# A change to a kernel

A Trainium2 kernel in raw Bass. Each change is traced through the code before it is run; then its result is given, and at the end why.

## The inputs

From the reference program:

~~~python
D_MODEL = 1024
BATCH = 1
SEQ = 256
DEPTH = 2
HEAD_DIM = 64
N_SB = 6
N_DSA = 6
N_IDX = 8
IDX_DIM = 64
TOPK_MAX = 256
N_HG = 4
HG_DK = 128
HG_DV = 64
D_FF = 4 * D_MODEL
ROPE_THETA = 500000.0
ROT_DIM = HEAD_DIM // 4
Q_BLOCK = 128
HG_CHUNK = 64
EPS = 1e-6
F_MIN = 1e-12
NEG = -1e30
W_SB = N_SB * HEAD_DIM
W_DSA = N_DSA * HEAD_DIM
W_HF = N_HG * HG_DK
W_HV = N_HG * HG_DV
IDX_SCALE = (IDX_DIM * N_IDX) ** -0.5
SPLITS = (W_SB, W_SB, W_SB,
          W_DSA, HEAD_DIM, HEAD_DIM,
          N_IDX * IDX_DIM, IDX_DIM, N_IDX,
          W_HF, W_HF, W_HV, W_HV,
          D_MODEL, D_MODEL, D_MODEL)
D_IN = sum(SPLITS)
N_MIXERS = 2
N_HY_LAYERS = (DEPTH + 1) // 2
N_AT_LAYERS = DEPTH // 2
D_MIX = D_MODEL
MEM_LEN = 256
MEM_HEADS = 4
D_MEM = MEM_HEADS * HEAD_DIM
D_MAIN = D_MIX - D_MEM
N_Q_HEADS = D_MAIN // HEAD_DIM
N_KV_HEADS = 4
GQA_GROUP = N_Q_HEADS // N_KV_HEADS
GRID_W = 64
ROPE_THETA_2 = 10000.0
ROPE_AXIS_DIM = HEAD_DIM // 2
HY_ORDER = 2
HY_SHORT = 3
def setup_inputs(seed=0):
    out = dict(first_inputs(seed))
    for name, value in second_inputs(seed + 1).items():
        if name != "x":
            out[name + "_2"] = value
    return out
def setup_inputs(seed=0):
    import zlib
    import numpy as np
    out = dict(_drawn_inputs(seed))
    spreads = {}
    factors = {'qn_dsa': 8.0,
     'kn_dsa': 8.0,
     'hgrn_lb': 3.936,
     'hgrn_onorm': 5.246,
     'ffn_norm_g_2': 3.47,
     'mem_norm_g_2': 8.0,
     'final_norm_g_2': 2.868,
     'hy_filt_b1_2': 5.543,
     'hy_filt_b2_2': 7.032,
     'hy_filt_freq_2': 8.0,
     'at_q_norm_g_2': 8.0,
     'at_k_norm_g_2': 8.0}
    for name, (base, spread) in spreads.items():
        noise = np.random.default_rng([zlib.crc32(name.encode()), seed]).standard_normal(out[name].shape)
        drawn = base * np.exp(spread * noise) if base else spread * noise
        out[name] = __import__('jax').numpy.asarray(drawn.astype(out[name].dtype))
    for name, factor in factors.items():
        out[name] = (out[name] * factor).astype(out[name].dtype)
    return out
~~~

## The kernel

This version passes the check below. Parts that the changes do not touch are left out, as marked.

~~~python
import math
from contextlib import ExitStack, contextmanager
import numpy as np
import concourse.bass as bass
from concourse import mybir
F32 = mybir.dt.float32
I32 = mybir.dt.int32
ALU = mybir.AluOpType
ACT = mybir.ActivationFunctionType
AX = mybir.AxisListType.X
P = 128
T = 256
NT = T // P
D = 1024
ND = D // P
DEPTH = 2
HD = 64
EPS = 1e-6
NEG = -1e30
N_SB = N_DSA = 6
N_IDX = 8
K_TOP = min(256, T // 4)
N_HG = 4
HG_DK = 128
D_FF = 4 * D
ROT = HD // 4
F_MIN = 1e-12
IDX_SCALE = (HD * N_IDX) ** -0.5
C_SQ, C_SK, C_SV = 0, 384, 768
C_DSA = 1152
W_DSA = 384 + 64 + 64 + 512 + 64 + 8
C_HQ = C_DSA + W_DSA
C_HI = C_HQ + 1024
C_GATE = C_HI + 512
D_IN = C_GATE + 3 * D
NBLK = 17
HG_LEVELS = (128, 64, 32, 16, 8, 4, 2, 1)
MASKED = (16, 8, 4, 2, 1, 0)
D_MAIN = 768
NM = D_MAIN // P
N_QH, N_KV, N_MEM = 12, 4, 4
N_EXP = 16
CAP = 2 * T // N_EXP
E_FF = 768
N_FEAT = 33
FILT = 64
ORD = 2
NC2 = ORD * D_MAIN
SLOTS = 6
SLOT = 3072
TINY = -3.0e38
class Signal:
    def __init__(self, prog, name, start=0):
        self.prog, self.name, self.count = prog, name, start
        self.sem = prog.nc.alloc_semaphore(name)
        prog.signals.append(self)
    def mark(self):
        return Mark(self, self.count, self.prog.loop)
class Mark:
    def __init__(self, signal, count, loop):
        self.signal, self.count, self.loop = signal, count, loop
    def value(self):
        loop = self.loop
        if loop is None:
            return self.count
        per = loop.per.get(self.signal.name, 0)
        if loop.closed:
            return self.count + (loop.n - 1) * per
        return loop.reg * per + self.count if per else self.count
class Loop:
    def __init__(self, name, n, per):
        self.name, self.n, self.per, self.closed, self.reg = name, n, per, False, None
class Engine:
    def __init__(self, prog, eng, name):
        self.prog, self.eng, self.name = prog, eng, name
        self.sig = Signal(prog, "s_" + name)
        self.seen = {}
    def __call__(self, *marks):
        for m in marks:
            if m is None:
                continue
# ... lines 82 to 90 left out
    def done(self, inst, signal=None):
        s = signal or self.sig
        inst.then_inc(s.sem, 1)
        s.count += 1
        return s.mark()
    @property
    def last(self):
        return self.sig.mark()
class Program:
    def __init__(self, nc, per_iteration):
# ... lines 101 to 111 left out
        self.ring = nc.alloc_sbuf_tensor("ring", [P, SLOTS, SLOT], F32)
        self.units = self.units_used = 0
        self.psum = nc.alloc_psum_tensor("psum", [P, 4, 2, 512], F32)
        self.free_marks = [[] for _ in range(4)]
        self.free_order = [0, 1, 2, 3]
    def meet(self):
        marks = [e.sig.mark() for e in self.engines] + [self.used.mark()]
        for e in self.engines:
            e(*[m for m in marks if m.count])
        self.free_marks = [[] for _ in range(4)]
    @contextmanager
    def loop_of(self, name, n):
        loop = Loop(name, n, self.per_iteration.get(name, {}))
        start = {s.name: s.count for s in self.signals}
        with self.nc.Fori(0, n) as i:
            loop.reg = i
            self.loop = loop
            self.meet()
            yield i
        self.loop = None
        gave = {s.name: s.count - start.get(s.name, 0) for s in self.signals}
        gave = {k: v for k, v in gave.items() if v}
        if name in self.per_iteration:
            assert gave == self.per_iteration[name]
        self.per_iteration[name] = gave
        loop.per, loop.closed = gave, True
        for s in self.signals:
            s.count += (n - 1) * gave.get(s.name, 0)
        self.units_used += (n - 1) * gave.get("used", 0)
    def dma(self, engine, name, pairs, *after):
        s = Signal(self, f"in_{name}")
        engine(*after)
        for to, of in pairs:
            engine.eng.dma_start(to, of).then_inc(s.sem, 16)
            s.count += 16
        return s.mark()
    def unit(self, src, rows, cols):
        slot = self.units % SLOTS
        need = Mark(self.used, self.units_used + 1, self.loop)
        self.sp(need)
        s = self.landed[slot]
        view = self.ring[:, slot, 0:rows * cols].rearrange("p (c n) -> p c n", c=rows)
        self.nc.sync.dma_start(view, src.rearrange("(c p) n -> p c n", p=P)).then_inc(s.sem, 16)
        s.count += 16
        self.units += 1
        self.units_used += 1
        return view, s.mark()
    def take(self):
        i = self.free_order.pop(0)
        self.pe(*self.free_marks[i])
        return i, self.psum[:, i, :, :]
    def give(self, i, *marks):
        self.free_marks[i] = list(marks)
        self.free_order.append(i)
class Kernel:
    def __init__(self, nc, per_iteration, ins, consts, out, probe=None):
        self.nc, self.ins, self.c, self.out = nc, ins, consts, out
        self.prog = Program(nc, per_iteration)
        p = self.prog
        self.PE, self.A, self.V, self.G = p.pe, p.act, p.dve, p.pool
        self.probes = probe
        self.room, self.names = ExitStack(), {}
    def probe(self, name, ap, *after):
        if self.probes is not None:
            o = self.nc.dram_tensor("dbg_" + name, tuple(ap.shape), F32, kind="ExternalOutput").ap()
            self.probes.append("dbg_" + name)
            m = self.prog.dma(self.G, "dbg_" + name, [(o, ap)], *after)
            self.G(m)
    def sb(self, name, shape, dt=F32):
        self.names[name] = self.names.get(name, 0) + 1
        name += f"_{self.names[name]}" if self.names[name] > 1 else ""
        return self.room.enter_context(self.nc.sbuf_tensor(name, shape, dt))
    def flat(self, t):
        return t[:, :, :].rearrange("p a b -> p (a b)")
    @contextmanager
    def scope(self):
        outer = self.room
        with ExitStack() as self.room:
            yield
            self.prog.meet()
        self.room = outer
    def rstd(self, ss, n, out, after):
        V, A = self.V, self.A
        V(after)
        m = V.done(V.eng.tensor_scalar(out, ss, 1.0 / n, EPS, ALU.mult, ALU.add))
        A(m)
        m = A.done(A.eng.activation(out, out, ACT.Sqrt))
        V(m)
        return V.done(V.eng.reciprocal(out, out))
    def normed_rows(self, x, xn, *after):
        V, A = self.V, self.A
        A(*after)
        V(*after)
        for tt in range(NT):
# ... lines 206 to 213 left out
    def turned(self, xn, xT, gain, *after):
        PE, A, V, p = self.PE, self.A, self.V, self.prog
        PE(*after, self.m_ident)
        marks = []
        for c in range(0, ND, 4):
            i, ps = p.take()
# ... lines 220 to 226 left out
            for k in range(4):
                o, s = xT[:, c + k, :], ps[:, k // 2, (k % 2) * T:(k % 2) * T + T]
                g = gain[:, c + k:c + k + 1]
                if k // 2:
                    a = A.done(A.eng.activation(o, s, ACT.Copy, scale=g))
                else:
                    v = V.done(V.eng.tensor_scalar(o, s, g, None, ALU.mult))
            p.give(i, a, v)
            marks = [a, v]
        return marks
    def unit(self, src, rows, cols):
        u, m = self.prog.unit(src, rows, cols)
        self.PE(m)
        return u
    def project_T(self, src, xT, cols, evacuate):
        PE, p = self.PE, self.prog
        u = self.unit(src, ND, cols)
        n = cols // P
        i, ps = p.take()
# ... lines 246 to 252 left out
        p.give(i, *evacuate(n, flat, m))
    def project(self, src, xT, cols, evacuate):
        PE, p = self.PE, self.prog
        u = self.unit(src, ND, cols)
        i, ps = p.take()
        for tt in range(NT):
            for d in range(ND):
                last = PE.eng.matmul(ps[:, tt, 0:cols], xT[:, d, tt * P:(tt + 1) * P], u[:, d, :],
                                     start=d == 0, stop=d == ND - 1)
        m = PE.done(last, p.used)
        p.give(i, *evacuate(ps[:, :, 0:cols], m))
    def copy_to(self, dst, engine=None, scale=None):
        at = [0]
        def evacuate(n, ps, m):
            o = dst[:, at[0]:at[0] + n, :]
            at[0] += n
            return [self.copy(o, ps, m, engine, scale)]
        return evacuate
    def copy(self, o, i, m, engine=None, scale=None):
        engine = engine or self.A
        engine(m)
        if engine is self.A:
            r = engine.done(engine.eng.activation(o, i, ACT.Copy, scale=1.0 if scale is None else scale))
        elif scale is None:
            r = engine.done(engine.eng.tensor_copy(o, i))
        else:
            r = engine.done(engine.eng.tensor_scalar(o, i, scale, None, ALU.mult))
        self.m_copy = r
        return r
    def accumulate(self, srcs, lhsT, x, after):
        PE, V, p = self.PE, self.V, self.prog
# ... lines 284 to 287 left out
        k, nk = 0, sum(r for _, r in srcs)
        for src, rows in srcs:
            u = self.unit(src, rows, D)
            for r in range(rows):
                for tt in range(NT):
# ... lines 293 to 298 left out
        V(m)
        marks = []
        for tt in range(NT):
            marks.append(V.done(V.eng.tensor_tensor(x[:, tt, :], x[:, tt, :],
                                                    pair[tt].rearrange("p a b -> p (a b)"), ALU.add)))
        p.give(i, marks[0])
        p.give(j, marks[1])
        return marks
    def row_panels(self, w, n):
        out, at = [], 0
        while at < n:
            r = min(3, n - at)
            out.append((w[at * P:(at + r) * P, :], r))
            at += r
        return out
    def setup(self):
        p, c, ins, sb = self.prog, self.c, self.ins, self.sb
        PE, A, V, G = self.PE, self.A, self.V, self.G
# ... lines 317 to 326 left out
        for name in ("norm_mix", "norm_mlp", "hgrn_lb", "mix_norm_g_2", "ffn_norm_g_2", "mem_norm_g_2"):
            a = ins[name]
            n = math.prod(a.shape) // P
            flat = a.rearrange("a (b p) -> (a b) p", p=P) if len(a.shape) == 2 else a.rearrange("(b p) -> b p", p=P)
            rows.append((at, n, flat))
            self.col[name] = at
# ... lines 333 to 351 left out
    def gains(self, name, l=0):
        at = self.col[name] + l * ND
        return self.par[:, 0, at:at + ND]
    def block1_memory(self):
        sb, p, c, A, G = self.sb, self.prog, self.c, self.A, self.G
# ... lines 357 to 364 left out
        self.rot = self.dT[:, 0:4, 0:NBLK * 8]
        self.score = sb("score", [P, NT, T])
        self.work = sb("work", [P, NT, T])
        self.top8 = sb("top8", [P, NT, 8])
        self.small = sb("small", [P, 64])
        self.big1 = self.xn[:, :, :].rearrange("p a (b t) -> p (a b) t", t=T)[:, 0:6, :]
        self.big2 = sb("big2", [P, 6, T])
        self.hqT = sb("hqT", [P, N_HG, T])
        self.hkT = sb("hkT", [P, N_HG, T])
        self.hbT = sb("hbT", [P, N_HG, T])
        self.hw = self.gate[:, 3 * ND:3 * ND + N_HG, :]
        self.hw2 = self.gate[:, 3 * ND + N_HG:4 * ND, :]
        self.hvg = sb("hvg", [P, NT, 512])
        self.att = sb("att", [P, N_HG, 384])
        self.ones = sb("ones", [P, T])
        self.negu = sb("negu", [P, P])
        self.negone = sb("negone", [P, P])
        self.strict = sb("strict", [P, P])
        self.lvl = sb("lvl", [P, len(MASKED), 32])
        self.rc = sb("rc", [P, NT, NBLK * 8])
        self.rsn = sb("rsn", [P, NT, NBLK * 8])
        self.m_c1 = p.dma(G, "consts1", [
            (self.negu[:, :], c["negu"]), (self.strict[:, :], c["strict"]),
            (self.lvl[:, :, :], c["levels"]), (self.rc[:, :, :], c["dsa_cos"]),
            (self.rsn[:, :, :], c["dsa_sin"])])
        V = self.V
        V.done(V.eng.memset(self.negone[:, :], -1.0))
        V.done(V.eng.memset(self.ones[:, :], 1.0))
        self.m_set1 = V.done(V.eng.memset(self.att[:, :, :], 0.0))
        self.gcur = sb("gcur", [P, 2 * ND])
        self.lb = sb("lb", [P, DEPTH, N_HG])
        self.lbc = sb("lbc", [P, 2, N_HG])
        self.qkg = sb("qkg", [P, 2, HD])
        self.og = sb("og", [P, 1])
        at = self.col["hgrn_lb"]
        a = [self.par[:, 0, at + l * N_HG:at + (l + 1) * N_HG] for l in range(DEPTH)]
        s = self.small
        V(self.m_par)
        V.done(V.eng.tensor_tensor(s[:, 0:4], a[0], a[1], ALU.max))
        V(V.last)
        V.done(V.eng.tensor_tensor(s[:, 4:8], a[0], s[:, 0:4], ALU.subtract))
        m = V.done(V.eng.tensor_tensor(s[:, 8:12], a[1], s[:, 0:4], ALU.subtract))
        A(m)
        m = A.done(A.eng.activation(s[:, 4:12], s[:, 4:12], ACT.Exp))
        V(m)
        V.done(V.eng.tensor_tensor(s[:, 12:16], s[:, 4:8], s[:, 8:12], ALU.add))
        V(V.last)
        V.done(V.eng.reciprocal(s[:, 12:16], s[:, 12:16]))
        V(V.last)
        V.done(V.eng.tensor_tensor(s[:, 4:8], s[:, 4:8], s[:, 12:16], ALU.mult))
        V.done(V.eng.tensor_tensor(s[:, 8:12], s[:, 8:12], s[:, 12:16], ALU.mult))
        V(V.last)
        V.done(V.eng.tensor_tensor(s[:, 16:20], s[:, 4:8], s[:, 8:12], ALU.add))
        V.done(V.eng.tensor_tensor(self.lb[:, 0, :], s[:, 4:8], s[:, 4:8], ALU.subtract))
        V(V.last)
        V.done(V.eng.tensor_tensor(self.lb[:, 1, :], s[:, 16:20], s[:, 4:8], ALU.subtract))
    def layer_vectors(self, l):
        p, V, G, ins = self.prog, self.V, self.G, self.ins
        par, ds = self.par, bass.ds
        qk = [(self.qkg[:, k, :], ins[n][ds(l, 1), :].broadcast_to((P, HD)))
              for k, n in enumerate(("qn_dsa", "kn_dsa"))]
        og = [(self.og[h * HD:(h + 1) * HD, :], ins["hgrn_onorm"][ds(l, 1), :].rearrange("a d -> d a"))
              for h in range(2)]
        self.m_lv = p.dma(G, "layer_vectors", qk + og)
        V.done(V.eng.tensor_copy(self.gcur[:, 0:ND], par[:, 0, ds(self.col["norm_mix"] + l * ND, ND)]))
        V.done(V.eng.tensor_copy(self.gcur[:, ND:], par[:, 0, ds(self.col["norm_mlp"] + l * ND, ND)]))
        V.done(V.eng.tensor_copy(self.lbc[:, 0, :], self.lb[:, ds(l, 1), :].rearrange("p a b -> p (a b)")))
        V(V.last)
        self.m_cur = V.done(V.eng.tensor_scalar(self.lbc[:, 1, :], self.lbc[:, 0, :], -1.0, 1.0, ALU.mult, ALU.add))
    def sb_scores(self, c):
        PE, A, V, p = self.PE, self.A, self.V, self.prog
        PE(self.m_sqk)
        i, ps = p.take()
        for h in range(2):
            r = slice(h * HD, (h + 1) * HD)
            PE.eng.matmul(ps[:, h, 0:T], self.skT[r, c, 0:P], self.sqT[r, c, :], start=True,
                          stop=False, skip_group_check=True)
            last = PE.eng.matmul(ps[:, h, T:T + P], self.skT[r, c, P:T], self.sqT[r, c, P:T],
                                 start=False, stop=False, skip_group_check=True)
        m = PE.done(last)
        z = ps[:, :, 0:384]
        e = self.big1[:, 3 * (c % 2):3 * (c % 2) + 3, :].rearrange("p a b -> p (a b)").rearrange("p (h n) -> p h n", h=2)
        A(m, self.sb_free[c % 2])
        for f, src, kw in ((ACT.Abs, z, {}), (ACT.Exp, e, {"scale": -1.0}), (ACT.Ln, e, {"bias": 1.0})):
            m = A.done(A.eng.activation(e, src, f, **kw))
            A(m)
        V(m, self.m_c1)
        V.done(V.eng.scalar_tensor_tensor(out=e, in0=z, scalar=0.0, in1=e, op0=ALU.max, op1=ALU.add))
        V(V.last)
        for h in range(2):
            d = e[:, h, :].rearrange("p (a b) -> p a b", a=3)[:, 0:3:2, :]
            m = V.done(V.eng.tensor_tensor(d, d, self.strict[:, :].unsqueeze(1).broadcast_to((P, 2, P)),
                                           ALU.mult))
        self.sb_state[c] = (i, ps, e, m)
    def sb_weights(self, c):
        PE, A, G = self.PE, self.A, self.G
        i, ps, e, m = self.sb_state[c]
        PE(m, self.m_set1)
        for h in range(2):
            PE.eng.matmul(ps[:, h, 0:384], self.negu[:, :], e[:, h, :], start=False, stop=False,
                          skip_group_check=True)
            last = PE.eng.matmul(ps[:, h, P:T], self.negone[:, :], e[:, h, T:384], start=False,
                                 stop=True, skip_group_check=True)
        m = PE.done(last)
        A(m)
        m = A.done(A.eng.activation(e, ps[:, :, 0:384], ACT.Exp))
        self.prog.give(i, m)
        G(m)
        for h in range(2):
            d = e[:, h, :].rearrange("p (a b) -> p a b", a=3)[:, 0:3:2, :]
            m = G.done(G.eng.affine_select(out=d, in_=d, compare_op=ALU.is_gt, fill=0.0, base=0,
                                           pattern=[[0, 2], [1, P]], channel_multiplier=-1))
        self.sb_state[c] = (e, m)
    def sb_values(self, c, sb_oT):
        PE, p = self.PE, self.prog
        e, m = self.sb_state[c]
        PE(m, self.m_sv)
        i, ps = p.take()
        for h in range(2):
            o, f = slice(h * HD, (h + 1) * HD), slice((2 * c + h) * HD, (2 * c + h + 1) * HD)
            PE.eng.matmul(ps[o, h, 0:T], self.sv[:, 0, f], e[:, h, 0:T], start=True, stop=False,
                          skip_group_check=True)
            last = PE.eng.matmul(ps[o, h, P:T], self.sv[:, 1, f], e[:, h, T:384], start=False,
                                 stop=True, skip_group_check=True)
        m = PE.done(last)
        self.sb_free[c % 2] = m
        for h in range(2):
            o = slice(h * HD, (h + 1) * HD)
            m = self.copy(sb_oT[o, c, :], ps[o, h, 0:T], m, self.V)
        p.give(i, m)
        return m
    def branch(self, k, w, nrow, oT, after):
        PE, V, G, p = self.PE, self.V, self.G, self.prog
        PE(*after)
        u = self.unit(w, nrow, D)
        for f in range(0, ND, 4):
            i, ps = p.take()
            for q in range(4):
                for r in range(nrow):
                    last = PE.eng.matmul(ps[:, q // 2, (q % 2) * T:(q % 2) * T + T],
                                         u[:, r, (f + q) * P:(f + q + 1) * P], oT[:, r, :],
                                         start=r == 0, stop=r == nrow - 1)
            m = PE.done(last, p.used if f + 4 == ND else None)
            V(m, self.m_gate)
            y = ps.rearrange("p a (b t) -> p (a b) t", t=T)
            g = self.gate[:, k * ND + f:k * ND + f + 4, :]
            if k == 0:
                m = V.done(V.eng.tensor_tensor(self.mixT[:, f:f + 4, :], y, g, ALU.mult))
            else:
                m = V.done(V.eng.tensor_tensor(g, y, g, ALU.mult))
                G(m, self.m_mix.get(f))
                m2 = self.m_mix[f] = G.done(G.eng.tensor_tensor(self.mixT[:, f:f + 4, :], self.mixT[:, f:f + 4, :], g, ALU.add))
            p.give(i, m)
        return m if k == 0 else m2
    def dsa_rows(self):
        V, G = self.V, self.G
# ... lines 521 to 526 left out
        V(V.last)
        m = V.done(V.eng.tensor_reduce(self.small[:, 0:14], sq.rearrange("p (x e) -> p x e", e=HD), AX, ALU.add))
        m = self.rstd(self.small[:, 0:14], HD, self.small[:, 16:30], m)
        V(m)
        r = self.small[:, 16:30].rearrange("p (a h) -> p a h", a=2)
        for tt in range(NT):
            V.done(V.eng.tensor_tensor(qk[:, tt], qk[:, tt], r[:, tt].unsqueeze(2).broadcast_to((P, 7, HD)), ALU.mult))
        V(V.last)
        for tt in range(NT):
# ... lines 536 to 542 left out
        for tt in range(NT):
# ... lines 544 to 551 left out
            V.done(V.eng.tensor_tensor(x1, t[0], t[1], ALU.subtract))
            m = V.done(V.eng.tensor_tensor(x2, t[2], t[3], ALU.add))
            V(m)
        dup = sq[:, 0:512].rearrange("p (a k h e) -> p a k h e", a=2, k=2, h=2)
        for tt in range(NT):
# ... lines 557 to 560 left out
    def dsa_turn(self):
        PE, p, d = self.PE, self.prog, self.dsa
        PE(self.m_rows)
        dup = self.dup
        def src(j, tt):
            if j < 3:
                return d[:, tt, j * P:(j + 1) * P]
            if j in (3, 8):
                return dup[:, tt, 0 if j == 3 else 1].rearrange("p h e -> p (h e)")
            return d[:, tt, 512 + (j - 4) * P:512 + (j - 3) * P]
        order = [4, 5, 6, 7, 8, 0, 1, 2, 3]
        for g in range(0, 9, 4):
            js = order[g:g + 4]
            i, ps = p.take()
            for q, j in enumerate(js):
                for tt in range(NT):
                    last = PE.eng.transpose(ps[:, q // 2, (q % 2) * T + tt * P:(q % 2) * T + tt * P + P],
                                            src(j, tt), self.ident[:, :])
            m = PE.done(last)
            flat = ps.rearrange("p a (b t) -> p (a b) t", t=T)
# ... lines 581 to 589 left out
        self.m_dT = done[-1]
    def dsa_index(self, tt):
        PE, A, V, G, p = self.PE, self.A, self.V, self.G, self.prog
        n = (tt + 1) * P
        PE(self.m_dT)
        sc = self.score[:, tt, 0:n]
        hs = 4 if tt else 8
        first = True
        for h0 in range(0, N_IDX, hs):
            i, ps = p.take()
            for j in range(h0, h0 + hs):
                r = slice((j % 2) * HD, (j % 2 + 1) * HD)
                k = (j - h0) // 2
                last = PE.eng.matmul(ps[:, j % 2, k * n:(k + 1) * n],
                                     self.dT[r, 4 + j // 2, tt * P:(tt + 1) * P], self.dT[r, 8, 0:n],
                                     start=True, stop=True)
            m = PE.done(last)
            rel = self.big1[:, 0:4, :].rearrange("p a b -> p (a b)")
            A(m, self.m_rel)
            m = A.done(A.eng.activation(rel, ps.rearrange("p a b -> p (a b)"), ACT.Relu))
            p.give(i, m)
            V(m)
            for j in range(h0, h0 + hs):
                k = (j % 2) * (hs // 2) + (j - h0) // 2
                w = self.dsa[:, tt, 1088 + j:1089 + j]
                if first:
                    m = V.done(V.eng.tensor_scalar(sc, rel[:, k * n:(k + 1) * n], w, None, ALU.mult))
                else:
                    V(m)
                    m = V.done(V.eng.scalar_tensor_tensor(out=sc, in0=rel[:, k * n:(k + 1) * n], scalar=w, in1=sc,
                                                          op0=ALU.mult, op1=ALU.add))
                first = False
            self.m_rel = m
        G(m)
        self.m_sc[tt] = G.done(G.eng.affine_select(out=sc, in_=sc, compare_op=ALU.is_ge, fill=NEG, base=tt * P,
                                                   pattern=[[-1, n]], channel_multiplier=1))
    def dsa_select(self):
        V = self.V
        V(*self.m_sc)
        for r in range(K_TOP // 8):
            for tt in range(NT):
                n = (tt + 1) * P
                src = self.score if r == 0 else self.work
                V(self.m_mr[tt])
                self.m_mr[tt] = V.done(V.eng.max(out=self.top8[:, tt, :], in_=src[:, tt, 0:n]))
            for tt in range(NT):
                n = (tt + 1) * P
                src = self.score if r == 0 else self.work
                V(self.m_mr[tt])
                self.m_mr[tt] = V.done(V.eng.match_replace(
                    out=self.work[:, tt, 0:n], in_to_replace=self.top8[:, tt, :],
                    in_values=src[:, tt, 0:n], imm_value=TINY))
        for tt in range(NT):
            n = (tt + 1) * P
            w, s = self.work[:, tt, 0:n], self.score[:, tt, 0:n]
            V(self.m_mr[tt])
            V.done(V.eng.tensor_scalar(w, w, 2 * NEG, None, ALU.is_lt))
            V(V.last)
            V.done(V.eng.scalar_tensor_tensor(out=w, in0=s, scalar=0.5 * NEG, in1=w, op0=ALU.is_gt, op1=ALU.mult))
            V(V.last)
            m = V.done(V.eng.tensor_scalar(w, w, -NEG, NEG, ALU.mult, ALU.add))
        self.m_bias = m
    def dsa_attend(self, tt):
        PE, A, V, p = self.PE, self.A, self.V, self.prog
        n = (tt + 1) * P
        bias = self.work[:, tt, 0:n]
        lg = self.big1[:, :, 0:n] if tt else self.big1[:, 0:3, :].rearrange("p a (b n) -> p (a b) n", n=P)
        slots = [0, 2, 1, 3, 4, 5] if tt else [0, 2, 4, 1, 3, 5]
        PE(self.m_dT)
        V(self.m_bias, self.m_lg)
        for group in ([[0, 2, 1, 3], [4, 5]] if tt else [[0, 2, 4, 1, 3, 5]]):
            i, ps = p.take()
            k = len(group) // 2
            for q, h in enumerate(group):
                r = slice((h % 2) * HD, (h % 2 + 1) * HD)
                last = PE.eng.matmul(ps[:, h % 2, (q % k) * n:(q % k + 1) * n],
                                     self.dT[r, h // 2, tt * P:(tt + 1) * P], self.dT[r, 3, 0:n], start=True, stop=True)
            m = PE.done(last)
            V(m)
            for b in range(2):
                s0 = slots.index(group[b * k])
                m = V.done(V.eng.scalar_tensor_tensor(
                    out=lg[:, s0:s0 + k, :], in0=ps[:, b, 0:k * n].rearrange("p (a n) -> p a n", n=n),
                    scalar=HD ** -0.5, in1=bias.unsqueeze(1).broadcast_to((P, k, n)), op0=ALU.mult, op1=ALU.add))
            p.give(i, m)
        V(V.last)
        s = self.small
        V.done(V.eng.tensor_reduce(s[:, 32:38], lg, AX, ALU.max))
        V(V.last)
        m = V.done(V.eng.tensor_scalar(s[:, 32:38], s[:, 32:38], -1.0, None, ALU.mult))
# ... lines 680 to 711 left out
    def ptv(self, kt):
        return self.big2[:, 3 * kt:3 * kt + 3, :].rearrange("p a b -> p (a b)").rearrange("p (h n) -> p h n", h=2)
    def hg_gates(self):
        A, V = self.A, self.V
        q, k, b = self.hqT, self.hkT, self.hbT
        V(self.m_hf)
        for h in range(N_HG):
            m = V.done(V.eng.tensor_scalar(b[:, h, :], k[:, h, :], self.lbc[:, 1, h:h + 1], self.lbc[:, 0, h:h + 1],
                                           ALU.mult, ALU.add))
        V(m)
        V.done(V.eng.tensor_scalar(k[:, :, :], b[:, :, :], -1.0, 1.0, ALU.mult, ALU.add))
        m = V.done(V.eng.tensor_scalar(self.hw[:, :, :], b[:, :, :], F_MIN, None, ALU.max))
        A(m)
        m = A.done(A.eng.activation(self.hw[:, :, :], self.hw[:, :, :], ACT.Ln))
        V(m, self.m_set1)
        for h in range(N_HG):
            m = V.done(V.eng.tensor_tensor_scan(b[:, h, :], self.ones[:, :], self.hw[:, h, :], 0.0, ALU.mult, ALU.add))
        self.m_b = m
    def hg_level(self, m_, w, free):
        A, V = self.A, self.V
        def halves(t):
            v = t[:, :, :].rearrange("p h t -> p (h t)").rearrange("p (n a m) -> p n a m", a=2, m=m_)
            return v[:, :, 0, :], v[:, :, 1, :]
# ... lines 735 to 746 left out
    def hg_big(self):
        PE, V, p = self.PE, self.V, self.prog
        for m_ in HG_LEVELS[:3]:
# ... lines 750 to 754 left out
            for s0 in range(0, T, 2 * m_):
                st, r = s0 // P, s0 % P
                t0 = s0 + m_
                col = t0 if st == 0 else T + t0 - P
                for h in range(N_HG):
                    last = PE.eng.matmul(ps[r:r + m_, st, h * P:h * P + m_], w[:, h, s0:s0 + m_], w[:, h, t0:t0 + m_],
# ... lines 761 to 769 left out
    def hg_small(self):
        PE, V, p = self.PE, self.V, self.prog
        part = self.gatebuf
        for g in range(0, len(MASKED), 3):
            i, ps = p.take()
            j = None
            for q, m_ in enumerate(MASKED[g:g + 3]):
                if m_:
# ... lines 778 to 781 left out
                    lw = rw = w
                else:
                    lw, rw = self.hkT, self.hqT
                    PE(self.m_b, self.m_hq)
                if q == 2:
                    j, ps2 = p.take()
                bank = ps[:, q, :] if q < 2 else ps2[:, 0, :]
                for h in range(N_HG):
                    for blk in range(T // 32):
# ... lines 791 to 806 left out
        for lv in range(1, len(MASKED)):
            V.done(V.eng.tensor_tensor(part[:, 0, 0:256], part[:, 0, 0:256], part[:, lv, 0:256], ALU.add))
            V(V.last)
        for r in range(4):
            q = slice(32 * r, 32 * r + 32)
            for st in range(2):
                col = 32 * r + (T if st else 0)
                m = V.done(V.eng.tensor_copy(self.att[q, :, col:col + 32],
                                             part[q, 0, 0:256].rearrange("p (h a t) -> p h a t", a=2, t=32)[:, :, st, :]))
        self.m_att = m
    def hg_out(self):
        PE, A, V, p = self.PE, self.A, self.V, self.prog
        PE(self.m_att, self.m_hvg)
        i, ps = p.take()
        for tt in range(NT):
            for h in range(N_HG):
                for kt in range(tt + 1):
                    col = tt * P if kt == 0 else T
                    last = PE.eng.matmul(ps[:, tt, h * HD:(h + 1) * HD], self.att[:, h, col:col + P],
                                         self.hvg[:, kt, h * HD:(h + 1) * HD], start=kt == 0, stop=kt == tt)
# ... lines 827 to 833 left out
        s = self.small
        m = V.done(V.eng.tensor_reduce(s[:, 48:56], sq.rearrange("p a (h e) -> p (a h) e", e=HD), AX, ALU.add))
        m = self.rstd(s[:, 48:56], HD, s[:, 56:64], m)
        V(m)
# ... lines 838 to 847 left out
        m = self.copy(self.hg_oT[:, :, :].rearrange("p a b -> p (a b)"), ps[:, 0, :], m, self.A, scale=self.og[:, 0:1])
        p.give(i, m)
        return m
    def mlp(self, l, ds):
        A, V, G, p, ins = self.A, self.V, self.G, self.prog, self.ins
        xn = self.normed_rows(self.x, self.xn, *self.m_xs)
        ready = self.turned(self.xn, self.xT, self.gcur[:, ND:], *xn)
        self.PE(*ready)
        hid, at = self.gate, [0]
        self.hid_marks = []
        def evacuate(n, ps, m):
            o = hid[:, at[0]:at[0] + n, :]
            at[0] += n
            A(m)
            m = A.done(A.eng.activation(o, ps, ACT.Relu))
            V(m)
            self.hid_marks.append(V.done(V.eng.tensor_tensor(o, o, o, ALU.mult)))
            return [m]
        w = ins["w_up"][ds(l, 1), :, :].rearrange("a d n -> (a d) n")
        for c in range(0, D_FF, 384):
            n = min(384, D_FF - c)
            self.project_T(w[:, c:c + n], self.xT, n, evacuate)
        w = ins["w_down"][ds(l, 1), :, :].rearrange("a d n -> (a d) n")
        self.m_xs = self.accumulate(self.row_panels(w, D_FF // P), hid, self.x, [self.hid_marks[-1]])
    def block1(self):
        p, ins, A, V, PE = self.prog, self.ins, self.A, self.V, self.PE
        self.block1_memory()
        self.gatebuf = self.mixT[:, 0:len(MASKED), :]
        self.hg_oT = self.skT[:, 0:2, :]
        self.dsa_oT = self.sqT[:, :, :]
        A(self.m_x)
        V(self.m_x)
        ds = bass.ds
        with p.loop_of("layers", DEPTH) as l:
            self.sb_state, self.sb_free = {}, [None, None]
            self.hw_free = [None, None]
            self.m_sc, self.m_mr = [None] * NT, [None] * NT
            self.m_rel = self.m_lg = self.m_pt = None
            self.m_mix = {}
            self.layer_vectors(l)
            xn = self.normed_rows(self.x, self.xn)
            V(self.m_cur)
            A(self.m_cur)
            ready = self.turned(self.xn, self.xT, self.gcur[:, 0:ND], *xn)
            PE(*ready)
            w = ins["w_in"][ds(l, 1), :, :].rearrange("a d n -> (a d) n")
            xT = self.xT
            self.project_T(w[:, C_SQ:C_SQ + 384], xT, 384, self.copy_to(self.sqT, scale=HD ** -0.5))
            self.project_T(w[:, C_SK:C_SK + 384], xT, 384, self.copy_to(self.skT))
            self.m_sqk = self.m_copy
            def evac(dst):
                def f(ps, m):
                    self.m_ev = self.copy(dst, ps, m)
                    return [self.m_ev]
                return f
            self.project(w[:, C_SV:C_SV + 384], xT, 384, evac(self.sv[:, :, :]))
            self.m_sv = self.m_ev
            self.sb_scores(0)
            for c in range(0, W_DSA, 384):
                n = min(384, W_DSA - c)
                self.project(w[:, C_DSA + c:C_DSA + c + n], xT, n, evac(self.dsa[:, :, c:c + n]))
                if c == 0:
                    self.sb_weights(0)
                    self.sb_scores(1)
                elif c == 384:
                    self.sb_values(0, self.oT)
                    self.sb_weights(1)
            self.m_dsa = self.m_ev
            self.sb_scores(2)
            self.sb_values(1, self.oT)
            self.dsa_rows()
            at = [0]
            def hqf(n, ps, m):
# ... lines 921 to 924 left out
                for k, j in enumerate(js):
                    dst = (self.hqT if j < N_HG else self.hkT)[:, j % N_HG, :]
                    self.m_hf = A.done(A.eng.activation(dst, ps[:, k, :], ACT.Sigmoid))
                for k, j in enumerate(js):
# ... lines 929 to 942 left out
            def silu_hg(ps, m):
                A(m)
                V(m)
                a = A.done(A.eng.activation(self.hvg[:, :, 256:512], ps, ACT.Sigmoid))
                V(a)
                self.m_hvg = V.done(V.eng.tensor_tensor(self.hvg[:, :, 256:512], ps, self.hvg[:, :, 256:512], ALU.mult))
                return [self.m_hvg]
# ... lines 950 to 955 left out
            def gates(n, ps, m):
                A(m)
                o = self.gate[:, gate_at[0]:gate_at[0] + n, :]
                gate_at[0] += n
                self.m_gate = A.done(A.eng.activation(o, ps, ACT.Sigmoid))
                return [self.m_gate]
            def gate_unit(k):
                c, n = ((0, 384), (384, 384), (768, 256))[k % 3]
                c += C_GATE + (k // 3) * D
                self.project_T(w[:, c:c + n], xT, n, gates)
# ... lines 966 to 984 left out
    def block2_memory(self):
        sb, p, ins, c = self.sb, self.prog, self.ins, self.c
        G, V, PE = self.G, self.V, self.PE
# ... lines 988 to 1000 left out
        p, ins, A, V, PE = self.prog, self.ins, self.A, self.V, self.PE
# ... lines 1002 to 1013 left out
    def attend_scores(self, k, tt, qT, kT, scale):
        PE, A, V, p = self.PE, self.A, self.V, self.prog
# ... lines 1016 to 1022 left out
        mx, sm = s[:, 8 * k:8 * k + 4], s[:, 16 + 8 * k:20 + 8 * k]
        V.done(V.eng.tensor_reduce(mx, ps.rearrange("p a (b n) -> p (a b) n", n=T), AX, ALU.max))
        V(V.last)
        m = V.done(V.eng.tensor_scalar(mx, mx, -scale, None, ALU.mult))
# ... lines 1027 to 1036 left out
        PE, A, V, p = self.PE, self.A, self.V, self.prog
# ... lines 1038 to 1064 left out
    def attend(self, jobs):
        out, held = [], None
        for n, job in enumerate(jobs + [None]):
            new = None
            if job:
                tt, qT, kT, v, oT = job
                new = (n % 2, tt, v, oT, self.attend_scores(n % 2, tt, qT, kT, HD ** -0.5))
            if held:
                out = self.attend_values(*held)
            held = new
        return out
    def half(self, h):
        return slice((h % 2) * HD, (h % 2 + 1) * HD)
    def cross_jobs(self, i):
        return [(tt, lambda h: self.cqT[self.half(h), h // 2, :],
                 lambda h: self.mkT[self.half(h), i, h // 2, :],
                 lambda kt, h: self.mv[:, i, kt, h * HD:(h + 1) * HD], self.mainT[:, NM:NM + 2, :])
                for tt in range(NT)]
    def sine(self, ps, bias, freq, h, tmp, m):
        A, V = self.A, self.V
        big = 1.5 * 2.0 ** 23
        hi = 6.28125
        V(m)
        V.done(V.eng.tensor_scalar(h, ps, bias, freq, ALU.add, ALU.mult))
        V(V.last)
        V.done(V.eng.tensor_scalar(tmp, h, 1 / (2 * math.pi), big, ALU.mult, ALU.add))
        V(V.last)
        V.done(V.eng.tensor_scalar(tmp, tmp, big, None, ALU.subtract))
        for part in (hi, 2 * math.pi - hi):
            V(V.last)
            V.done(V.eng.scalar_tensor_tensor(out=h, in0=tmp, scalar=-part, in1=h, op0=ALU.mult, op1=ALU.add))
        V(V.last)
        lim = 3.1415925
        m = V.done(V.eng.tensor_scalar(h, h, lim, -lim, ALU.min, ALU.max))
        A(m)
        return A.done(A.eng.activation(h, h, ACT.Sin))
    def hyena_filters(self):
        p, ins, c, sb = self.prog, self.ins, self.c, self.sb
        PE, A, V, G = self.PE, self.A, self.V, self.G
        with self.scope():
# ... lines 1105 to 1128 left out
            V(m)
            for w, src, b, dst in ((w1, featsT, 0, h1), (w2, h1, 1, h2)):
                i, ps = p.take()
                m = PE.done(PE.eng.matmul(ps[0:FILT, 0, 0:T], w[:, :], src[:, :], start=True, stop=True))
                m = self.sine(ps[0:FILT, 0, 0:T], vec[:, b:b + 1], vec[:, 2:3], dst[:, :], tmp[:, :], m)
                p.give(i, m)
# ... lines 1135 to 1137 left out
            for o in range(ORD):
                for q in range(2):
# ... lines 1140 to 1159 left out
                    V(m)
                    m = V.done(V.eng.tensor_scalar(rn[:, :], ps[:, 0, 0:384], 1e-6, None, ALU.add))
                    p.give(i, m)
                    V(m)
                    V.done(V.eng.reciprocal(rn[:, :], rn[:, :]))
                    V.done(V.eng.tensor_tensor(hs[:, :, blk], taps[:, :, 0, :], taps[:, :, 1, :], ALU.add))
                    m_taps = V.done(V.eng.tensor_tensor(hd[:, :, blk], taps[:, :, 0, :], taps[:, :, 1, :], ALU.subtract))
                    V(m_taps)
# ... lines 1168 to 1170 left out
            V(m)
            m = V.done(V.eng.tensor_tensor(hs[0:1, 0, :], hs[0:1, 0, :], skip, ALU.add))
            PE(m)
            for fc in range(4):
                src = hs if fc < 2 else hd
                for q in range(0, 4, 2):
                    i, ps = p.take()
                    for b in range(2):
                        for tt in range(NT):
                            last = PE.eng.matmul(ps[:, b, 0:384], self.dft[:, tt, fc * P:(fc + 1) * P],
                                                 src[:, tt, (q + b) * 384:(q + b + 1) * 384], start=tt == 0, stop=tt == 1)
                    m = PE.done(last)
                    o = self.spec[:, fc, q * 384:(q + 2) * 384].rearrange("p (b n) -> p b n", b=2)
                    m = self.copy(o, ps[:, :, 0:384], m, A if q else V)
                    p.give(i, m)
            V(*[e.last for e in (A, V)])
# ... lines 1187 to 1199 left out
    def spectrum(self, z, zf, m):
        PE, A, V, p = self.PE, self.A, self.V, self.prog
        PE(*m)
        marks = []
        for fc in range(4):
            i, ps = p.take()
# ... lines 1206 to 1211 left out
            p.give(i, m)
            marks.append(m)
        return marks
    def filtered(self, o, zf, pf, tmp, marks):
        V, G = self.V, self.G
        k = slice(o * D_MAIN, (o + 1) * D_MAIN)
        sp = self.spec
        V(*marks)
        G(*marks)
        G(V.last)
        mg = [G.done(G.eng.tensor_tensor(tmp[:, f, :], zf[:, 2 + f, :], sp[:, 2 + f, k], ALU.mult)) for f in range(2)]
# ... lines 1223 to 1229 left out
        V(V.last)
        return V.done(V.eng.tensor_tensor(pf[1], pf[1], tmp, ALU.add))
    def hyena(self):
        p, ins, sb = self.prog, self.ins, self.sb
        PE, A, V, G = self.PE, self.A, self.V, self.G
        NU = 3 * NM
        with self.scope():
# ... lines 1237 to 1254 left out
            def streams(c0):
                def f(n, ps, m):
# ... lines 1257 to 1261 left out
                    for j in (1, 2):
                        for k in range(c0, c0 + n):
                            V(V.last)
                            uc_marks[k] = V.done(V.eng.scalar_tensor_tensor(
                                out=ucT[:, k, :], in0=uT[:, k, j:j + T], scalar=sw[:, j * NU + k:j * NU + k + 1],
                                in1=ucT[:, k, :], op0=ALU.mult, op1=ALU.add))
                    return [m]
                return f
# ... lines 1270 to 1326 left out
    def gqa(self):
        p, ins, sb = self.prog, self.ins, self.sb
        PE, A, V, G = self.PE, self.A, self.V, self.G
        NH = N_QH + N_KV
        W = (NH + N_KV) * HD
        with self.scope():
# ... lines 1333 to 1353 left out
            V(m_qkv, m_in)
            marks = []
            for tt in range(NT):
                x = qkv[:, tt, 0:NH * HD]
# ... lines 1358 to 1361 left out
                V(V.last)
                m = V.done(V.eng.tensor_reduce(self.st[:, 32:48], sq.rearrange("p (h e) -> p h e", e=HD), AX, ALU.add))
                m = self.rstd(self.st[:, 32:48], HD, self.st[:, 48:64], m)
                V(m)
# ... lines 1366 to 1378 left out
                V.done(V.eng.tensor_tensor(v[:, 0], t[0], t[1], ALU.subtract))
                V.done(V.eng.tensor_tensor(v[:, 1], t[2], t[3], ALU.add))
                V(V.last)
                marks.append(V.done(V.eng.tensor_copy(dup[:, tt], x3[:, N_QH:NH].unsqueeze(2).broadcast_to((P, N_KV, 2, HD)))))
            PE(*marks)
            srcs = [lambda tt, c=c: qkv[:, tt, c * P:(c + 1) * P] for c in range(NM)]
            srcs += [lambda tt, c=c: dup[:, tt, c].rearrange("p a b -> p (a b)") for c in range(N_KV)]
            dst = [qT[:, c, :] for c in range(NM)] + [kT[:, c, :] for c in range(N_KV)]
            for g, n in ((0, 4), (4, 2), (6, 4)):
# ... lines 1388 to 1391 left out
                m = PE.done(last)
                o = qT[:, g:g + n, :] if g < NM else kT[:, g - NM:g - NM + n, :]
                m = self.copy(o, ps.rearrange("p a (b t) -> p (a b) t", t=T)[:, 0:n, :], m)
                p.give(i, m)
# ... lines 1396 to 1403 left out
    def experts(self, i):
        p, ins, sb = self.prog, self.ins, self.sb
        PE, A, V, G = self.PE, self.A, self.V, self.G
        NG = N_EXP // 4
        with self.scope():
            aff = sb("aff", [P, NT, N_EXP])
            affT = sb("affT", [N_EXP, T])
            work = sb("work2", [N_EXP, T])
            slot = sb("slot", [N_EXP, T])
            ones = sb("ones3", [N_EXP, T])
            top8 = sb("top8b", [N_EXP, 8])
            slots = sb("slots", [P, NT, N_EXP])
            pick = sb("pick", [P, NT, N_EXP * CAP])
# ... lines 1417 to 1440 left out
            lg = ps[:, 0, 0:NT * N_EXP].rearrange("p (a e) -> p a e", a=NT)
            V.done(V.eng.tensor_reduce(s[:, 0:NT], lg, AX, ALU.max))
            V(V.last)
            m = V.done(V.eng.tensor_tensor(af, lg, s[:, 0:NT].unsqueeze(2).broadcast_to((P, NT, N_EXP)), ALU.subtract))
# ... lines 1445 to 1447 left out
            V(m)
            V.done(V.eng.tensor_reduce(s[:, 4:4 + NT], af, AX, ALU.add))
            V(V.last)
            V.done(V.eng.reciprocal(s[:, 4:4 + NT], s[:, 4:4 + NT]))
# ... lines 1452 to 1461 left out
            for r in range(CAP // 8):
                src = affT if r == 0 else work
                V(V.last)
                V.done(V.eng.max(out=top8[:, :], in_=src[:, :]))
# ... lines 1466 to 1502 left out
    def expert_group(self, i, g, ds, pick, pick_g, shareT, share_g, xgT, sig, hid, hidT, y, gain):
        p, ins = self.prog, self.ins
        PE, A, V = self.PE, self.A, self.V
# ... lines 1506 to 1524 left out
        ky, py = p.take()
# ... lines 1526 to 1578 left out
        for tt in range(NT):
# ... lines 1580 to 1587 left out
    def block2(self):
        self.block2_memory()
        self.memory_kv()
        self.hyena()
        self.experts(0)
        self.gqa()
        self.experts(1)
    def finish(self):
        p, V, A = self.prog, self.V, self.A
# ... lines 1597 to 1610 left out
    def run(self):
        self.setup()
        with self.scope():
            self.block1()
        self.block2()
        self.finish()
        self.room.close()
_DRAM_CONSTS = ("ident", "negu", "strict", "levels", "dsa_cos", "dsa_sin")
def constants():
# ... lines 1620 to 1637 left out
    cos, sin = (np.tile(g(ang.astype(np.float64))[:, None, :], (1, NBLK, 1)) for g in (np.cos, np.sin))
# ... lines 1639 to 1659 left out
    pos = np.stack([np.repeat(np.arange(T // 64), 64), np.tile(np.arange(64), T // 64)], 1).astype(f)
# ... lines 1661 to 1665 left out
OUT = "out_0_dram"
def build(new_bass, arrays):
    per_iteration = {}
    for _ in range(2):
        nc = new_bass()
        aps = {n: nc.dram_tensor(n, a.shape, F32, kind="ExternalInput").ap() for n, a in arrays.items()}
        ins = {n[3:]: a for n, a in aps.items() if n.startswith("in_")}
        consts = {n[6:]: a for n, a in aps.items() if n.startswith("const_")}
        out = nc.dram_tensor(OUT, (1, T, D), F32, kind="ExternalOutput").ap()
        Kernel(nc, per_iteration, ins, consts, out).run()
    return nc
def kernel(**inputs):
    import concourse.bacc as bacc
    from concourse.bass_utils import run_bass_kernel_spmd
    arrays = {f"in_{n}": np.ascontiguousarray(a) for n, a in inputs.items()}
    arrays |= {f"const_{n}": a for n, a in constants().items()}
    nc = build(lambda: bacc.Bacc("TRN2", target_bir_lowering=False, num_devices=1), arrays)
    r = run_bass_kernel_spmd(nc, [arrays], core_ids=[0])
    return r.results[0][OUT]
~~~

## The check

Each version is built for the chip and then run in the instruction-level simulator with its race detector on. The run must end, and the outputs must be finite and agree with the reference within bounds. A version can fail by a data race, a semaphore race, a deadlock, NaN or inf, wrong values, a read of memory that it has not written, or a refusal by the build. The simulator fills memory that was never written with NaN and refuses most reads of bytes that still belong to an earlier tile.

## Change 1, to the kernel above

~~~diff
--- before.py
+++ after.py
@@ -396,6 +396,8 @@
         self.lbc = sb("lbc", [P, 2, N_HG])
         self.qkg = sb("qkg", [P, 2, HD])
         self.og = sb("og", [P, 1])
+        self.idle = sb("idle", [P, 1])
+        self.m_idle = G.done(G.eng.memset(self.idle[:, :], 0.0))
         at = self.col["hgrn_lb"]
         a = [self.par[:, 0, at + l * N_HG:at + (l + 1) * N_HG] for l in range(DEPTH)]
         s = self.small
@@ -431,6 +433,10 @@
         V.done(V.eng.tensor_copy(self.lbc[:, 0, :], self.lb[:, ds(l, 1), :].rearrange("p a b -> p (a b)")))
         V(V.last)
         self.m_cur = V.done(V.eng.tensor_scalar(self.lbc[:, 1, :], self.lbc[:, 0, :], -1.0, 1.0, ALU.mult, ALU.add))
+    def held_back(self, t, *marks):
+        G = self.G
+        G(*marks, self.m_idle)
+        self.m_idle = G.done(G.eng.tensor_tensor(t, t, t, ALU.max))
     def sb_scores(self, c):
         PE, A, V, p = self.PE, self.A, self.V, self.prog
         PE(self.m_sqk)
@@ -469,7 +475,7 @@
         A(m)
         m = A.done(A.eng.activation(e, ps[:, :, 0:384], ACT.Exp))
         self.prog.give(i, m)
-        G(m)
+        self.held_back(self.idle[:, :], m)
         for h in range(2):
             d = e[:, h, :].rearrange("p (a b) -> p a b", a=3)[:, 0:3:2, :]
             m = G.done(G.eng.affine_select(out=d, in_=d, compare_op=ALU.is_gt, fill=0.0, base=0,
@@ -620,29 +626,33 @@
                                                           op0=ALU.mult, op1=ALU.add))
                 first = False
             self.m_rel = m
-        G(m)
+        self.held_back(self.idle[:, :], m)
         self.m_sc[tt] = G.done(G.eng.affine_select(out=sc, in_=sc, compare_op=ALU.is_ge, fill=NEG, base=tt * P,
                                                    pattern=[[-1, n]], channel_multiplier=1))
     def dsa_select(self):
         V = self.V
+        step = self.topk_step
+        V.eng.sem_clear(step)
         V(*self.m_sc)
+        V.done(V.eng.tensor_copy(self.top8[:, 0, 0:1], self.score[:, 0, 0:1]))
+        n_step = 0
         for r in range(K_TOP // 8):
+            src = self.score if r == 0 else self.work
+            for tt in range(NT):
+                if r:
+                    V.eng.wait_ge(step, n_step - 1)
+                V.eng.max(out=self.top8[:, tt, :], in_=src[:, tt, 0:(tt + 1) * P]).then_inc(step, 1)
+                n_step += 1
             for tt in range(NT):
                 n = (tt + 1) * P
-                src = self.score if r == 0 else self.work
-                V(self.m_mr[tt])
-                self.m_mr[tt] = V.done(V.eng.max(out=self.top8[:, tt, :], in_=src[:, tt, 0:n]))
-            for tt in range(NT):
-                n = (tt + 1) * P
-                src = self.score if r == 0 else self.work
-                V(self.m_mr[tt])
-                self.m_mr[tt] = V.done(V.eng.match_replace(
-                    out=self.work[:, tt, 0:n], in_to_replace=self.top8[:, tt, :],
-                    in_values=src[:, tt, 0:n], imm_value=TINY))
+                V.eng.wait_ge(step, n_step - 1)
+                V.eng.match_replace(out=self.work[:, tt, 0:n], in_to_replace=self.top8[:, tt, :],
+                                    in_values=src[:, tt, 0:n], imm_value=TINY).then_inc(step, 1)
+                n_step += 1
+        V.eng.wait_ge(step, n_step)
         for tt in range(NT):
             n = (tt + 1) * P
             w, s = self.work[:, tt, 0:n], self.score[:, tt, 0:n]
-            V(self.m_mr[tt])
             V.done(V.eng.tensor_scalar(w, w, 2 * NEG, None, ALU.is_lt))
             V(V.last)
             V.done(V.eng.scalar_tensor_tensor(out=w, in0=s, scalar=0.5 * NEG, in1=w, op0=ALU.is_gt, op1=ALU.mult))
@@ -878,10 +888,11 @@
         A(self.m_x)
         V(self.m_x)
         ds = bass.ds
+        self.topk_step = p.nc.alloc_semaphore("topk_step")
         with p.loop_of("layers", DEPTH) as l:
             self.sb_state, self.sb_free = {}, [None, None]
             self.hw_free = [None, None]
-            self.m_sc, self.m_mr = [None] * NT, [None] * NT
+            self.m_sc = [None] * NT
             self.m_rel = self.m_lg = self.m_pt = None
             self.m_mix = {}
             self.layer_vectors(l)
~~~

### Trace

1. The diff, in order.
- `block1_memory`: new SBUF tensor `idle` [P, 1], a Pool memset, and mark `m_idle`.
- `held_back`: a Pool wait on the given marks and `m_idle`, then an in-place Pool `tensor_tensor` max and a new `m_idle`.
- `sb_weights` and `dsa_index`: `G(m)` becomes `held_back(self.idle[:, :], m)` ahead of `affine_select`.
- `dsa_select`: a raw semaphore `step`, cleared by Vector; an added `tensor_copy` from `score[:, 0, 0:1]` to `top8[:, 0, 0:1]`; max and match_replace increment `step` and wait on it; the `m_mr` waits are gone.
- `block1`: `topk_step` is allocated before the loop and `m_mr` initialisation is removed.

2. Space and operand legality of `idle`. It needs 4 bytes per partition of payload. The total cannot be formed from the printed lines, and the growth is small. Both inputs and the output of the Pool max are SBUF fp32, with no PSUM operand. The memset writes all 128 rows before the first read, and `G(*marks, self.m_idle)` waits for it.

3. Is `m_idle` right across the loop? The mark taken in `block1_memory` has `loop` None, so its value is a plain count already reached on both trips. On trip 0 the first `held_back` waits for the memset. On trip 1 the same instruction follows trip 0's last `held_back`, whose result that constant does not cover. `loop_of` calls `self.meet()` at the head of each trip, and that waits on every engine's signal, Pool's own included. Later calls chain through the new mark. Order holds.

4. Do the added Pool increments upset loop counts? `loop_of` measures `gave` in the first build and asserts equality in the second. `build` starts with an empty `per_iteration` and both passes trace the same code, so both give the same larger count. `topk_step` is not in `p.signals`, and its values never enter that arithmetic.

5. Is the Activation or Vector result still awaited before `affine_select`? `held_back` passes `m` to `G`, and the select sits behind it on the Pool queue. In `sb_weights` the select edits `e` after the Exp; in `dsa_index` it edits `sc` after the last Vector multiply-add. Neither uses `idle`. The old wait survives.

6. Values of `step`, with K_TOP = min(256, 64) = 64, so 8 rounds of 4 increments, 32 in all.
- r = 0: max0 raises 1 and max1 raises 2, neither with a step wait. mr0 has n_step = 2 and waits for 1 (max0). mr1 has n_step = 3 and waits for 2 (max1).
- r = 1: max0 has n_step = 4 and waits for 3, so mr0 is done; max1 waits for 4, mr1 done; mr0 waits for 5; mr1 waits for 6.
- r = 4: n_step starts at 16; the four waits are 15, 16, 17, 18.
- r = 7: n_step starts at 28; waits are 27, 28, 29, 30. The final wait is for 32.
Every value is reached by earlier instructions, so nothing hangs.

7. Can another increment meet those waits early? Only Vector instructions raise `step`, and the Trainium skill's TensorE page calls the Vector queue strict FIFO. Value 3 therefore stands for max0, max1 and mr0. The read of `work[:, 0]` by the next max0 and its overwrite of `top8[:, 0, :]` are both behind mr0. For tt = 1 the same holds at value 4. At r = 0 match_replace reads `score`, while later rounds read `work`, as before.

8. The clear. Trip 0 clears a fresh semaphore. On trip 1, trip 0's `V.eng.wait_ge(step, n_step)` has already seen 32, so no increment is pending, and clear and waits share one engine's program. The new increments are issued after the clear. No semaphore race shows.

9. Removed waits and later readers. The tail lost `V(self.m_mr[tt])`, but `wait_ge(step, 32)` precedes both `tensor_scalar` calls on `work`. Later V marks come after that wait, so other engines that wait on them also inherit the top-k work.

10. The added copy and its neighbours. Before it stands `V(*self.m_sc)`, which closes the read of `score[:, 0, 0:1]` against Pool's select. After it comes, for r = 0, `if r:` false, so there is no wait, then `V.eng.max(out=self.top8[:, 0, :], ...)`. The copy writes element 0 of `top8[:, 0, :]`, and max0 writes elements 0 to 7: the same 4 bytes in each of 128 partitions. Does any line order the two writes? The copy increments `s.sem` of Vector's own signal through `V.done`, while `step` counts only max and match_replace. mr0's wait for 1 comes after the conflicting write. No `V(V.last)` stands between.

11. Is queue order enough? The skill's VectorE page says the DRAIN is a start-to-start gap, not a data-visibility fence, and measures stale same-engine reads without a semaphore. It speaks of read-after-write; on write-after-write the Trainium skill does not say. FIFO issue cannot itself be cited as landing order. Elsewhere the kernel waits on Vector itself where buffers are reused: `V(m)` at the end of the `dsa_rows` trip and `V(m_taps)` in `hyena_filters`. That agrees with a detector that wants such pairs ordered, without proving it. Numerically, if the writes land in order, max0 overwrites the copied value and the result is unchanged.

12. Remaining places. `top8` on trip 1 is separated from trip 0 by `meet`. No remaining printed line reads `m_mr`; parts of `dsa_attend` and `block1` are left out. The copy is legal: SBUF fp32 to SBUF fp32, same quadrant.

13. Weighing. The counts, the clear, the Pool chain and the removed waits all close. The one open pair is `tensor_copy` into `top8[:, 0, 0:1]` followed at once by max into `top8[:, 0, :]`, two Vector writes to the same bytes with no semaphore between. It is met on the first trip and on every schedule. The forecast is a data race report there; the doubt is whether the detector lets two in-order writes of one engine stand, in which case the version would pass.

Verdict before the run: it fails with a data race (chance of passing: 32 in 100).

### Result

The version was refused by the build.

~~~text
AssertionError: tensor_tensor on nc.gpsimd: max with in0 dt.float32, in1 dt.float32 and out dt.float32 has no Pool-engine datapath: with a floating-point out the Pool engine runs only pow, or add, subtract and mult on floating-point inputs (neuron-cc: NCC_IBIR766 "the Pool engine only supports pow/add/subtract/mult for float TensorTensor", or NCC_IXCG966 / NCC_IXCG083 when in0 is a 32- or 64-bit integer); use nc.vector.tensor_tensor
  line 1625, in run: self.block1()
  line 921, in block1: self.sb_weights(0)
  line 478, in sb_weights: self.held_back(self.idle[:, :], m)
  line 439, in held_back: self.m_idle = G.done(G.eng.tensor_tensor(t, t, t, ALU.max))
~~~

## Trying a fix

The message refuses a Pool `tensor_tensor` whose op is max with `in0`, `in1` and `out` all float32; with a float output, Pool runs only pow, or add, subtract and mult. The change's line in `held_back`, `G.eng.tensor_tensor(t, t, t, ALU.max)`, is that instruction, and `sb_weights(0)` reaches it first; `dsa_index` would reach the same line later. Step 2 checked memory and dtype but not the op. A repair can take an op that Pool has and that leaves `idle` at the 0.0 of its memset: mult gives 0.0 again. Mending the helper serves both callers and keeps the delay on Pool. The refusal came before `dsa_select` was built, so the unordered pair of step 10, the copy and the first max on `top8`, is still untested; `V(V.last)` orders it.

~~~diff
--- before.py
+++ after.py
@@ -437,5 +437,5 @@
         G = self.G
         G(*marks, self.m_idle)
-        self.m_idle = G.done(G.eng.tensor_tensor(t, t, t, ALU.max))
+        self.m_idle = G.done(G.eng.tensor_tensor(t, t, t, ALU.mult))
     def sb_scores(self, c):
         PE, A, V, p = self.PE, self.A, self.V, self.prog
@@ -636,4 +636,5 @@
         V(*self.m_sc)
         V.done(V.eng.tensor_copy(self.top8[:, 0, 0:1], self.score[:, 0, 0:1]))
+        V(V.last)
         n_step = 0
         for r in range(K_TOP // 8):
~~~

The message lists mult among Pool's float operations, and 0.0 times 0.0 keeps `idle` finite and unchanged. The new Vector wait puts the copy's write before the first max. Neither edit changes an increment count or allocates space, and the wait asks for an increment already issued. The remaining risk is the raw `step` semaphore, whose clear and counted waits have not yet been built or run; steps 6 to 8 find them sound, so a pass is likely. Chance of passing: 84 in 100.

The patched version passed the check.

The run confirms that mult in place of max clears the refusal and that the rest passes; the patched version was not run on a chip. This cures the fault for the check: `idle` stays 0.0 and both Pool delays remain. No run tested `V(V.last)` alone, so its need is not proven. No other printed Pool `tensor_tensor` needs mending.

## Why change 1 failed

The rule that decides the case comes from the message: whether Pool can run a `tensor_tensor` depends on the operation as well as on the dtype, and max on float32 is not among the operations it runs. Before the change, both places held only `G(m)`, a wait that issues no Pool arithmetic, so the rule had nothing to refuse there. The kept Pool calls fit it: `branch` uses `ALU.add` and `filtered` uses `ALU.mult`. No second fault was shown by a run.

On a chip. The build refuses this version, so no program exists and nothing reaches a chip.

The trace in hindsight. Step 2 went wrong. Its sentence "Both inputs and the output of the Pool max are SBUF fp32, with no PSUM operand" is true, but the step took memory and dtype for the whole of legality and never asked whether Pool has max. The printed Pool `tensor_tensor` calls of the kernel use only `ALU.add` and `ALU.mult`, which made max a new operation there; the rule itself is not in the printed code.

Steps 10, 11 and 13 named another possible fault, the copy into `top8[:, 0, 0:1]` before max0. The refused build stopped before it, and the patched version puts a wait between the two writes, so whether the race detector would report the pair was not tested. Step 10's overlap is real in the code.

Step 13 was wrong to count the Pool chain among the parts that "all close", since the chain holds the illegal max. Its forecast and the verdict named a data race, while the version was refused by the build.

The `step` counts in step 6 stand: 8 rounds of 4, 32 in all.

To carry over. When a change adds a Pool `tensor_tensor` with a floating-point output, check the ALU operation as well as memory and dtype: the message allows only pow, or add, subtract and mult on floating-point inputs. An operation no existing Pool call uses deserves that check before any ordering question.
